# A change to a kernel

A Trainium2 kernel in raw Bass. Each change is traced through the code before it is run; then its result is given, and at the end why.

## The inputs

From the reference program:

~~~python
D_MODEL = 1024
BATCH = 1
SEQ = 512
DEPTH = 1
HEAD_DIM = 64
NSA_HEADS = 8
NSA_KV_HEADS = 2
NSA_GROUP = NSA_HEADS // NSA_KV_HEADS
SB_HEADS = 8
CMP_LEN = 32
CMP_STRIDE = 16
CMP_HIDDEN = 256
SEL_LEN = 64
SEL_TOPK = 4
WINDOW = 512
Q_BLOCK = 128
N_BUCKETS = 32
MAX_DISTANCE = 128
D_FF = 4 * D_MODEL
EPS = 1e-6
NEG = -1e30
FORCE_BONUS = 1e4
NSA_Q_W = NSA_HEADS * HEAD_DIM
NSA_KV_W = NSA_KV_HEADS * HEAD_DIM
SB_W = SB_HEADS * HEAD_DIM
SPLITS = (NSA_Q_W, 6 * NSA_KV_W, 3 * NSA_HEADS, 3 * SB_W, 2 * D_MODEL)
IN_COLS = sum(SPLITS)
kernel_name = 'hybrid_nsa_stickbreaking_block'
_drawn_inputs = setup_inputs
def setup_inputs(seed: int = 0) -> dict:
    key = jax.random.key(seed)
    ks = jax.random.split(key, 20)
    def nrm(k, shape, scale):
        return jax.random.normal(k, shape, jnp.float32) * scale
    flat_in = CMP_LEN * HEAD_DIM
    return {
        'x': nrm(ks[0], (BATCH, SEQ, D_MODEL), 1.0),
        'norm_attn': 1.0 + nrm(ks[1], (DEPTH, D_MODEL), 0.1),
        'w_in': nrm(ks[2], (DEPTH, D_MODEL, IN_COLS), D_MODEL ** -0.5),
        'rel_bias': nrm(ks[3], (N_BUCKETS, NSA_HEADS), 0.5),
        'cmp_k_pe': nrm(ks[4], (DEPTH, CMP_LEN, HEAD_DIM), 0.1),
        'cmp_k_w1': nrm(ks[5], (DEPTH, flat_in, CMP_HIDDEN), flat_in ** -0.5),
        'cmp_k_b1': nrm(ks[6], (DEPTH, CMP_HIDDEN), 0.02),
        'cmp_k_w2': nrm(ks[7], (DEPTH, CMP_HIDDEN, HEAD_DIM), CMP_HIDDEN ** -0.5),
        'cmp_v_pe': nrm(ks[8], (DEPTH, CMP_LEN, HEAD_DIM), 0.1),
        'cmp_v_w1': nrm(ks[9], (DEPTH, flat_in, CMP_HIDDEN), flat_in ** -0.5),
        'cmp_v_b1': nrm(ks[10], (DEPTH, CMP_HIDDEN), 0.02),
        'cmp_v_w2': nrm(ks[11], (DEPTH, CMP_HIDDEN, HEAD_DIM), CMP_HIDDEN ** -0.5),
        'w_up_nsa': nrm(ks[12], (DEPTH, NSA_Q_W, D_MODEL), NSA_Q_W ** -0.5),
        'w_up_sb': nrm(ks[13], (DEPTH, SB_W, D_MODEL), SB_W ** -0.5),
        'w_out': nrm(ks[14], (DEPTH, D_MODEL, D_MODEL), D_MODEL ** -0.5),
        'norm_mlp': 1.0 + nrm(ks[15], (DEPTH, D_MODEL), 0.1),
        'w_ff1': nrm(ks[16], (DEPTH, D_MODEL, D_FF), D_MODEL ** -0.5),
        'w_ff2': nrm(ks[17], (DEPTH, D_FF, D_MODEL), D_FF ** -0.5),
        'norm_final': 1.0 + nrm(ks[18], (D_MODEL,), 0.1),
    }
def setup_inputs(seed=0):
    import zlib
    import numpy as np
    out = dict(_drawn_inputs(seed))
    spreads = {}
    factors = {'cmp_k_pe': 24.838, 'cmp_k_b1': 64.0, 'cmp_v_pe': 3.828, 'cmp_v_b1': 8.0}
    for name, (base, spread) in spreads.items():
        noise = np.random.default_rng([zlib.crc32(name.encode()), seed]).standard_normal(out[name].shape)
        drawn = base * np.exp(spread * noise) if base else spread * noise
        out[name] = __import__('jax').numpy.asarray(drawn.astype(out[name].dtype))
    for name, factor in factors.items():
        out[name] = (out[name] * factor).astype(out[name].dtype)
    return out
~~~

## The kernel

This version passes the check below. Parts that the changes do not touch are left out, as marked.

~~~python
import math
from contextlib import ExitStack
import numpy as np
import concourse.bass as bass
from concourse import mybir
F32 = mybir.dt.float32
F32R = mybir.dt.float32r
BF16 = mybir.dt.bfloat16
U32 = mybir.dt.uint32
ALU = mybir.AluOpType
ACT = mybir.ActivationFunctionType
AX = mybir.AxisListType
P = 128
T = 512
D = 1024
KT = D // P
RT = T // P
DH = 64
H = 8
G = 2
HG = H // G
PAIRS = 4
CL, CS = 32, 16
NC = (T - CL) // CS + 1
CM = 256
CI = CL * DH // P
NB = T // 64
TOPK = 4
BUCKETS = 32
FT = 4 * D // P
QF = 4
EPS = 1e-6
BIG = 1e30
FORCE = 1e4
P_CK, P_CV, P_V, P_KS, P_KW, P_QN = 0, 1, 2, 4, 5, 6
P_SV, P_SQK, P_GM = 10, 14, 22
P_UP = P_GM + 16
P_OUT = P_UP + 8
P_FF = P_OUT + 8
FF_ORDER = [(1, 0), (1, 1), (2, 0), (1, 2), (2, 1), (1, 3), (2, 2), (2, 3)]
NPANEL = P_FF + 8 * len(FF_ORDER)
RING = 4
GM_IN_ATT = 12
GM_SB = 4
UNITS = PAIRS * 2 * G * RT
SB_BEFORE = [24] + [12] * 7
SB_BEHIND = [12] + [0] * 7
NS_PRODUCTS = [0, 0, 24] + [0, 3, 2, 3, 3, 2, 3, 3, 2, 3] * 6 + [0]
def bank_plan():
    order = [(("pan", 0), 0), (("pan", 1), 1), (("v", 0), 2), ("rms", 5), (("v", 1), 3), ("vec0", 6), ("vec1", 7),
             ("rcol", 4), ("gn", 7), (("pan", 4), 0), (("pan", 5), 1), ("dt", 6),
             (("hid", 0), 5), (("pan", 6), 0), (("hid", 1), 6), (("pan", 7), 1), ("hidT", 4),
             (("pan", 8), 0), ("kcvc", 7), (("pan", 9), 1)]
    sv = [(("sv", i), 2 + i % 2) for i in range(4)]
    cs = [[(("cs", r, g), 4 + g) for g in range(G)] for r in range(RT)]
    ct = [(("ct", r), 6 + r % 2) for r in range(RT)]
    order += [sv[0], sv[1], *cs[0], sv[2], sv[3], *cs[1]]
    for i in range(8):
        order.append((("pan", P_SQK + i), i % 2))
        if i in (0, 2, 4, 6):
            order.append(ct[i // 2])
        if i in (1, 3):
            order += cs[2 + i // 2]
    order += [(("z", h, i), 3 * (h % 2) + i) for h in range(H) for i in range(3)]
    order += [(("osb", p), 6) for p in range(PAIRS)]
    order += [(("gm", i), 7) for i in range(GM_IN_ATT)]
    order += [(("s", u), u % 3) for u in range(UNITS)]
    order += [(("t", u), 3 + u % 2) for u in range(UNITS)]
    order += [(("ons", p), 5) for p in range(PAIRS)]
    order += [(("gm", i), 7 - i % 2) for i in range(GM_IN_ATT, 16)]
    for n in range(KT):
        order += [(("up0", n), 2 * (n % 2)), (("up1", n), 2 * (n % 2) + 1)]
    order += [(("out", n), 4 + n % 2) for n in range(KT)]
    order += [("rms2", 6)]
    for s, (which, q) in enumerate(FF_ORDER):
        order += [(("ff", s, n), n % 4 if which == 1 else 4 + n % 2) for n in range(8)]
    order += [("rms3", 7)]
    seen, use = {}, {}
    for name, b in order:
        assert name not in use, name
        use[name] = (b, seen.get(b, 0))
        seen[b] = seen.get(b, 0) + 1
    return use
USE = bank_plan()
# ... lines 85 to 98 left out
def unit(u):
    run, r = divmod(u, RT)
    p, bg = divmod(run, 2 * G)
    return p, bg // G, bg % G, r, run
def block_kernel(nc, xT, panels, w_gn, norms, rel_bias, pe, w1, b1, w2, onehot, cst, outT):
    with ExitStack() as ctx:
        top = [nc.sbuf_base + (-nc.sbuf_base) % 64]
        fence = ctx.enter_context(nc.sbuf_tensor("arena", [P, (nc.sbuf_usable_end - top[0] - 256) // 4], F32))
        limit = nc.sbuf_usable_end
        def place(name, shape, dt=F32, at=None):
            size = int(np.prod(shape[1:])) * (2 if dt == BF16 else 4)
            size += (-size) % 64
            start = top[0] if at is None else at
            if at is None:
                top[0] += size
            assert start + size <= limit, (name, start + size - limit)
            return nc.alloc_sbuf_tensor_at(name, shape, dt, offset=start)
        def sem(name):
            return ctx.enter_context(nc.semaphore(name))
# ... lines 118 to 120 left out
        rstd_b = place("rstd_b", [P, T])
        tmp = place("tmp", [P, 2, T])
        ones = place("ones", [P, P])
# ... lines 124 to 127 left out
        hh = place("hh", [P, KT, T], F32R)
        hl = place("hl", [P, KT, T], F32R)
        at_q = top[0]
        qn_h = place("qn_h", [P, PAIRS, T], F32R)
        qn_l = place("qn_l", [P, PAIRS, T], F32R)
        kn_h = place("kn_h", [P, 2, T], F32R)
        kn_l = place("kn_l", [P, 2, T], F32R)
        at_sbq = top[0]
# ... lines 136 to 141 left out
        sv = place("sv", [P, RT, H * DH])
# ... lines 143 to 145 left out
        at_gm = top[0]
        gm = place("gm", [P, GM_IN_ATT, T])
        small = top[0]
        ident = place("ident", [P, P])
# ... lines 150 to 158 left out
        rcol = place("rcol", [P, RT])
        gate = place("gate", [P, RT, H, 3])
        dmat = place("dmat", [P, H, 56])
        kc_h = place("kc_h", [P, 32], F32R)
        kc_l = place("kc_l", [P, 32], F32R)
        vc = place("vc", [P, G, DH])
        maskT = place("maskT", [2 * NB, 2, P], BF16)
        nmin = place("nmin", [P, 4])
# ... lines 167 to 173 left out
        bm = [place(f"bm{i}", [P, CI, G * NC], at=at_gm + 8192 + 4096 * i) for i in range(2)]
        oneh = place("oneh", [BUCKETS + 1, 2 * T], at=at_gm + 16384)
        vec = place("vec", [H, 2 * T], at=at_gm + 20480)
        hid = place("hid", [G * NC, 2, CM], at=at_gm + 16384)
        hidTk = place("hidTk", [P, 2, G, 32], at=at_gm + 18432)
        hidTv = place("hidTv", [P, 2, G, 4, 32], at=at_gm + 18944)
        kc32 = place("kc32", [P, 32], at=at_gm + 20992)
        c_t = place("c_t", [P, H, NC], at=at_gm + 8192)
        c_p = place("c_p", [P, 2, H, 32], at=at_gm + 9216)
        c_g = place("c_g", [P, 2, H, 32], at=at_gm + 11264)
# ... lines 184 to 191 left out
        w1s = [place("w1k", [P, CI, CM], at=at_g), place("w1v", [P, CI, CM], at=at_sbk)]
        sqt = place("sqt", [P, 2, T], at=at_sbq)
        sqs = place("sqs", [P, T], at=at_sbq + 4096)
        dts = place("dts", [55, H, P], at=at_sbq + 6144)
        relx = place("relx", [BUCKETS + 1, H], at=at_sbq + 10240)
        pes = place("pes", [P, 2, CI], at=at_sbq + 10304)
        b1s = place("b1s", [1, 2, CM], at=at_sbq + 10496)
        w2k = place("w2k", [P, 2, 2, DH], at=at_sbq + 12544)
        w2v = place("w2v", [P, 2, DH], at=at_sbq + 13568)
        cstb = place("cstb", [P, 2 * P + 2 * T], at=at_sbv)
        gns = place("gns", [P, KT, 3 * H], at=at_sbv + 5632)
        gn_h = place("gn_h", [P, KT, 3 * H], F32R, at=at_sbv + 6400)
        gn_l = place("gn_l", [P, KT, 3 * H], F32R, at=at_sbv + 7168)
        KOFF = [0, T, 2 * T, T + 3 * P]
        KLEN = [T - P * k for k in range(RT)]
        SBW = 2 * T + 2 * P
# ... lines 208 to 222 left out
        bank = [ctx.enter_context(nc.psum_tensor(f"bank{i}", [P, T], F32)) for i in range(8)]
        full = [sem(f"bank{i}_full") for i in range(8)]
        free = [sem(f"bank{i}_free") for i in range(8)]
        def claim(eng, name):
            b, n = USE[name]
            if n:
                eng.wait_ge(free[b], n)
            return bank[b]
        def filled(ins, name):
            ins.then_inc(full[USE[name][0]], 1)
        def result(eng, name):
            b, n = USE[name]
            eng.wait_ge(full[b], n + 1)
            return bank[b]
        def emptied(ins, name):
            ins.then_inc(free[USE[name][0]], 1)
        def stored(eng, name):
            b, n = USE[name]
            eng.wait_ge(free[b], n + 1)
        x_in = [sem(f"x_in{i}") for i in range(KT)]
        small_in, cst_in, gn_in, cmp_in = sem("norms_in"), sem("constants_in"), sem("gate_weights_in"), sem("cmp_weights_in")
        vec_out, dt_in, x2_in = sem("bias_out"), sem("bias_rows_in"), [sem("cmp_k_tokens_in"), sem("cmp_v_tokens_in")]
# ... lines 245 to 249 left out
        rst, gn_split, gate_st = sem("rstd_ready"), sem("gate_weights_split"), sem("branch_gate_steps")
        t_hi, t_lo = sem("tmp_hi"), sem("tmp_lo")
        bm_done, kc_cp, kc_split = sem("block_matrices"), sem("kc_copied"), sem("kc_split")
# ... lines 253 to 261 left out
        vf = nc.dram_tensor("bias_by_distance", [H, 2 * T], F32, kind="Internal").ap()
        def gate_tile(i):
            return gm[:, i, :] if i < GM_IN_ATT else gm2[:, i - GM_IN_ATT, :]
        SB_A = [(0, 0, T), (1, T, 2 * T), (2, 2 * T, SBW)]
        def stick_pv_done(eng, h):
            if h % 2:
                result(eng, ("osb", h // 2))
            else:
                eng.wait_ge(pv_sb, h // 2 + 1)
        def sparse_pv_done(eng, run):
            p, bg = divmod(run, 2 * G)
            if bg == 2 * G - 1:
                result(eng, ("ons", p))
            else:
                eng.wait_ge(s_pv, (2 * G - 1) * p + bg + 1)
        block = ctx.enter_context(nc.Block())
        @block.sync
        def _(sp):
            def panel(p):
                if p >= RING:
                    sp.wait_ge(w_lo, p - RING + 1)
                sp.dma_start(wraw[p % RING][:], panels[p].rearrange("p (k m) -> p k m", k=8)).then_inc(w_in[p % RING], 16)
            panel(0)
            for k in range(KT):
# ... lines 286 to 291 left out
            sp.dma_start(oneh[:], onehot).then_inc(cst_in, 16)
            sp.dma_start(ident[:], cst[:, 2 * P + 2 * T:3 * P + 2 * T]).then_inc(cst_in, 16)
            sp.dma_start(gns[:], w_gn).then_inc(gn_in, 16)
            sp.dma_start(pes[:], pe).then_inc(cmp_in, 16)
            sp.dma_start(b1s[:], b1).then_inc(cmp_in, 16)
            sp.dma_start(w2k[:, :, 0, :], w2[0]).then_inc(cmp_in, 16)
            sp.dma_start(w2k[:, :, 1, :], w2[0]).then_inc(cmp_in, 16)
            sp.dma_start(w2v[:], w2[1]).then_inc(cmp_in, 16)
            for i in range(2):
                sp.dma_start(w1s[i][:], w1[i]).then_inc(cmp_in, 16)
            sp.dma_start(cstb[:], cst[:, 0:2 * P + 2 * T]).then_inc(cst_in, 16)
            sp.dma_start(tables[:], cst[:, 3 * P + 2 * T:]).then_inc(cst_in, 16)
            for p in range(RING, NPANEL):
                panel(p)
                if p == P_GM + GM_SB + 3:
                    stick_pv_done(sp, H - 1)
                    sp.dma_start(hank[:], bass.AP(vf.tensor, 3 * P, [[1, P], [2 * T, H], [1, T]])).then_inc(hank_in, 16)
                if p == P_UP + 2:
                    sparse_pv_done(sp, 4 * PAIRS - 1)
# ... lines 311 to 316 left out
        def _(pool):
            for p in range(NPANEL):
                s = p % RING
                pool.wait_ge(w_hi, p + 1)
                nc.gpsimd.tensor_tensor(wlo[:, s], wraw[s][:], whi[:, s].bitcast(F32), ALU.subtract).then_inc(w_lo, 1)
        @block.scalar
        def _(act):
            A = nc.scalar.activation
            def exp_and_ln():
                nc.scalar.preload_act_table_set("natural_log_exp_and_others")
            exp_and_ln()
            act.dma_start(nrm[:], norms).then_inc(small_in, 16)
            def split(p):
                s = p % RING
                act.wait_ge(w_in[s], 16 * (p // RING + 1))
                if p >= RING:
                    result(act, panel_product(p - RING))
                A(whi[:, s], wraw[s][:], ACT.Copy).then_inc(w_hi, 1)
            act.wait_ge(small_in, 16)
            split(0)
            for k in range(KT):
                act.wait_ge(x_in[k], 16)
                A(hh[:, k], xs[:, k], ACT.Copy, scale=nrm[:, 0, k:k + 1]).then_inc(h_hi, 1)
                if k == 1:
                    split(1)
# ... lines 342 to 350 left out
            stored(act, "rms")
            A(rstd_b[:], rstd_b[:], ACT.Exp, scale=-0.5).then_inc(rst, 1)
            act.wait_ge(gn_in, 16)
            A(gn_h[:], gns[:], ACT.Copy).then_inc(gn_split, 1)
            stored(act, "vec0")
            stored(act, "vec1")
            act.dma_start(vf, vec[:]).then_inc(vec_out, 16)
            act.wait_ge(vec_out, 16)
            act.dma_start(dts[:], bass.AP(vf.tensor, 0, [[16, 55], [2 * T, H], [1, P]])).then_inc(dt_in, 16)
            nt = [0]
            def round_tmp(p, dst):
                stored(act, ("pan", p))
                A(dst, tmp[:, nt[0] % 2], ACT.Copy).then_inc(t_hi, 1)
                nt[0] += 1
            def cmp_exp(r):
                act.wait_ge(c_sub, r + 1)
                A(c_p[:, r % 2, :, 0:NC], c_t[:], ACT.Exp, scale=-1.0).then_inc(c_exp, 1)
            for i in range(2):
                split(4 + i)
                stored(act, ("pan", i))
                for g in range(G):
                    src = ckv[64 * g:64 * g + 64, i, :]
                    act.dma_start(x2[i][0:64, g, :], src).then_inc(x2_in[i], 16)
                    act.dma_start(x2[i][64:128, g, 0:T - 1], src[:, 1:T]).then_inc(x2_in[i], 16)
            stored(act, "gn")
            A(gate[:], gate[:], ACT.Exp, scale=-1.0).then_inc(gate_st, 1)
            split(6)
            split(7)
            split(8)
# ... lines 380 to 382 left out
            for j in range(PAIRS):
                split(P_QN + j + RING)
                round_tmp(P_QN + j, qn_h[:, j])
                if j in (0, 1):
                    ps = result(act, ("hid", j))
                    emptied(A(hid[:, j], ps[0:G * NC, 0:CM], ACT.Gelu_apprx_tanh), ("hid", j))
            exp_and_ln()
            act.wait_ge(kc_cp, 2)
            A(kc_h[:], kc32[:], ACT.Copy).then_inc(kc_split, 1)
            split(14)
            split(15)
# ... lines 394 to 403 left out
            def stick_weights(h):
                act.wait_ge(c_acc, h + 1)
                act.wait_ge(zlo, h + 1)
                for i, lo, hi in SB_A:
                    emptied(A(ew[h % 2][:, lo:hi], bank[3 * (h % 2) + i][:, 0:hi - lo], ACT.Exp), ("z", h, i))
            def stick_out_high(p):
                A(sq_h[:, p], result(act, ("osb", p))[:], ACT.Copy).then_inc(o_hi, 1)
            for h in range(H):
# ... lines 412 to 414 left out
                act.wait_ge(zc, 3 * h + 3)
                A(w[:], w[:], ACT.Exp).then_inc(ze, 1)
                act.wait_ge(ze, h + 1)
                A(w[:], w[:], ACT.Ln, bias=onec[:], scale=1.0).then_inc(zl, 1)
                if h:
                    stick_weights(h - 1)
# ... lines 421 to 426 left out
            for i in range(UNITS + 5):
# ... lines 428 to 446 left out
                if i >= 16 and i % 16 == 4:
                    p = i // 16 - 1
                    A(qn_h[:, p], result(act, ("ons", p))[:], ACT.Copy).then_inc(o_hi, 1)
            for i in range(16):
                j = i // 2 + 8 * (i % 2)
# ... lines 452 to 458 left out
            for n in range(KT):
                split(P_UP + n + RING)
                act.wait_ge(mxs, n + 1)
                A(hh[:, n], mx[2 * (n % 2)][:], ACT.Copy).then_inc(m_hi, 1)
            for n in range(KT):
                split(P_OUT + n + RING)
# ... lines 465 to 467 left out
                A(tmp[:, n % 2], x_res[:, n], ACT.Square).then_inc(x_sq, 1)
                A(h2h[:, n], x_res[:, n], ACT.Copy, scale=nrm[:, 1, n:n + 1]).then_inc(h2hi, 1)
            ps = result(act, "rms2")
            emptied(A(rstd_b[:], ps[:], ACT.Ln, bias=epsc[:], scale=1.0 / D), "rms2")
            stored(act, "rms2")
            A(rstd_b[:], rstd_b[:], ACT.Exp, scale=-1.0).then_inc(rs2, 1)
            nr = 0
            for s, (which, q) in enumerate(FF_ORDER):
# ... lines 476 to 493 left out
            stored(act, "rms3")
            A(tmp[:, 0], tmp[:, 0], ACT.Exp, scale=-0.5).then_inc(rs3, 1)
        @block.vector
        def _(dve):
            V = nc.vector
# ... lines 499 to 502 left out
            for k in range(KT):
                dve.wait_ge(h_hi, k + 1)
                V.scalar_tensor_tensor(out=hl[:, k], in0=xs[:, k], scalar=nrm[:, 0, k:k + 1], in1=hh[:, k].bitcast(F32),
                                       op0=ALU.mult, op1=ALU.subtract).then_inc(h_lo, 1)
            for k in range(KT):
                dve.wait_ge(sq_done, k + 1)
                if k == 0:
                    V.tensor_copy(sqs[:], sqt[:, 0]).then_inc(sqs_done, 1)
                else:
                    dve.wait_ge(sqs_done, k)
                    V.tensor_tensor(sqs[:], sqs[:], sqt[:, k % 2], ALU.add).then_inc(sqs_done, 1)
            dve.wait_ge(gn_split, 1)
            V.tensor_tensor(gn_l[:], gns[:], gn_h[:].bitcast(F32), ALU.subtract).then_inc(gn_split, 1)
            for i in range(2):
                ps = result(dve, f"vec{i}")
# ... lines 518 to 521 left out
                emptied(V.tensor_tensor(ckv[:, i], ps[:], rstd_b[:], ALU.mult), ("pan", i))
# ... lines 523 to 526 left out
            def values(name, i, dst, width):
                ps = result(dve, name)
                for a in range(2):
                    r = 2 * i + a
                    ins = V.tensor_scalar(dst[r], ps[:, width * a:width * a + width], rcol[:, r:r + 1], None, ALU.mult)
                emptied(ins, name)
            for i in range(2):
                values(("v", i), i, [nv[:, r].rearrange("p a b -> p (a b)") for r in range(RT)], 2 * P)
            ps = result(dve, "gn")
            for r in range(RT):
                ins = V.tensor_scalar(gate[:, r].rearrange("p h b -> p (h b)"), ps[:, 32 * r:32 * r + 24], rcol[:, r:r + 1],
                                      -80.0, ALU.mult, ALU.max)
            emptied(ins, "gn")
            dve.wait_ge(gate_st, 1)
            V.tensor_scalar(gate[:], gate[:], 1.0, None, ALU.add).then_inc(gate_st, 1)
            dve.wait_ge(gate_st, 2)
            V.reciprocal(gate[:], gate[:]).then_inc(gate_st, 1)
            dve.wait_ge(cst_in, 16 * 5)
            V.tensor_copy(negtri[:], cstb[:, 0:P]).then_inc(cast_done, 1)
            V.tensor_scalar(negones[:], ident[:], 0.0, -1.0, ALU.mult, ALU.add).then_inc(cast_done, 1)
            V.tensor_copy(diag_bf[:], cstb[:, P:2 * P]).then_inc(cast_done, 1)
            V.tensor_copy(ident_bf[:], ident[:]).then_inc(cast_done, 1)
            V.tensor_copy(blk_bf[:], cstb[0:2 * NB, 2 * P:2 * P + 2 * T].rearrange("p (g t) -> p g t", g=G)).then_inc(cast_done, 1)
            dve.wait_ge(cmp_in, 16 * 7)
            V.memset(hidTk[:], 0.0).then_inc(bm_done, 1)
            V.memset(hidTv[:], 0.0).then_inc(bm_done, 1)
            for i in range(2):
                dve.wait_ge(x2_in[i], 16 * 4)
                for g in range(G):
# ... lines 556 to 558 left out
                    V.tensor_tensor(bm[i][:, :, NC * g:NC * g + NC], view,
                                    pes[:, i, :].unsqueeze(2).to_broadcast([P, CI, NC]), ALU.add).then_inc(bm_done, 1)
            ps = result(dve, "dt")
            emptied(V.tensor_copy(dmat[:, :, 0:55], ps[:, 0:H * 56].rearrange("p (h m) -> p h m", h=H)[:, :, 0:55]), "dt")
            nt = [0]
            def evac(name, scale, lo, hi):
                i = nt[0]
                nt[0] += 1
                ps = result(dve, name)
                if i >= 2:
                    dve.wait_ge(t_lo, i - 1)
                ins = V.scalar_tensor_tensor(out=tmp[:, i % 2], in0=ps[:], scalar=scale, in1=rstd_b[:],
                                             op0=ALU.mult, op1=ALU.mult)
                emptied(ins, name)
                dve.wait_ge(t_hi, i + 1)
                V.tensor_tensor(lo, tmp[:, i % 2], hi.bitcast(F32), ALU.subtract).then_inc(t_lo, 1)
            evac(("pan", P_KS), 1.0, kn_l[:, 1], kn_h[:, 1])
            evac(("pan", P_KW), 1.0, kn_l[:, 0], kn_h[:, 0])
            evac(("pan", 6), -DH ** -0.5, qn_l[:, 0], qn_h[:, 0])
            evac(("pan", 7), -DH ** -0.5, qn_l[:, 1], qn_h[:, 1])
            ps = result(dve, "hidT")
            hk, hv = (ps[:, 124 * i:124 * i + 124].rearrange("p (m g c) -> p m g c", m=2, g=G) for i in range(2))
            V.tensor_copy(hidTk[:, :, :, 0:NC], hk)
            for m in range(2):
                for g in range(G):
                    ins = V.tensor_copy(hidTv[:, m, g, :, 0:NC], hv[:, m, g, :].unsqueeze(1).to_broadcast([P, 4, NC]))
            emptied(ins, "hidT")
            evac(("pan", 8), -DH ** -0.5, qn_l[:, 2], qn_h[:, 2])
            ps = result(dve, "kcvc")
            V.tensor_copy(kc32[0:64, :], ps[0:64, 0:32]).then_inc(kc_cp, 1)
            V.tensor_copy(kc32[64:128, :], ps[64:128, 32:64]).then_inc(kc_cp, 1)
            emptied(V.tensor_copy(vc[:], ps[:, 64:192].rearrange("p (g d) -> p g d", g=G)), "kcvc")
            evac(("pan", 9), -DH ** -0.5, qn_l[:, 3], qn_h[:, 3])
            dve.wait_ge(kc_split, 1)
            V.tensor_tensor(kc_l[:], kc32[:], kc_h[:].bitcast(F32), ALU.subtract).then_inc(kc_split, 1)
            def cmp_scores(r):
                dview = dmat[:, :, 30 + 8 * r - NC + 1:30 + 8 * r + 1][:, :, ::-1]
                if r:
                    dve.wait_ge(c_exp, r)
                for g in range(G):
                    hs = slice(HG * g, HG * g + HG)
                    ps = result(dve, ("cs", r, g))[:, 0:HG * 32].rearrange("p (h c) -> p h c", h=HG)
                    emptied(V.tensor_tensor(c_t[:, hs], ps[:, :, 0:NC], dview[:, hs], ALU.add), ("cs", r, g))
                for g in range(G):
                    stored(dve, ("cs", r, g))
                V.tensor_reduce(c_m[:, 0, :], c_t[:], AX.X, ALU.min).then_inc(c_min, 1)
                dve.wait_ge(c_min, r + 1)
                V.tensor_tensor(c_t[:], c_t[:], c_m[:, 0, :].unsqueeze(2).to_broadcast([P, H, NC]), ALU.subtract).then_inc(c_sub, 1)
            sel = [0]
            def step(ins):
                sel[0] += 1
                ins.then_inc(c_link, 1)
                dve.wait_ge(c_link, sel[0])
            def cmp_probs(r):
# ... lines 613 to 619 left out
                if r >= 2:
                    ct_read(r - 2)
                V.tensor_tensor(pg[:, :, 0:NC], pr[:, :, 0:NC], gate[:, r, :, 0].unsqueeze(2).to_broadcast([P, H, NC]), ALU.mult).then_inc(c_pready, 1)
                if r < 2:
                    return
# ... lines 625 to 637 left out
                step(V.tensor_reduce(c_k[:], c_e[:], AX.X, ALU.max))
                V.tensor_scalar(c_k[:], c_k[:], -BIG, BIG, ALU.mult, ALU.add).then_inc(c_pready, 1)
            def ct_read(r):
                ps = result(dve, ("ct", r))
                ins = V.tensor_copy(pct[:, :, P * r:P * r + P], ps[:, 0:2 * P].rearrange("p (g t) -> p g t", g=G))
                if r >= 2:
                    ins = V.tensor_copy(maskT[:, r - 2, :], ps[0:2 * NB, 2 * P:3 * P])
                emptied(ins, ("ct", r))
# ... lines 646 to 648 left out
            def sb_values(i):
                values(("sv", i), i % 2, [sv[:, r, 2 * P * (i // 2):2 * P * (i // 2) + 2 * P] for r in range(RT)], 2 * P)
# ... lines 651 to 671 left out
            def gate_logit(i):
                if i == GM_SB:
                    stick_pv_done(dve, H - 1)
                emptied(V.tensor_tensor(gate_tile(i), result(dve, ("gm", i))[:], rstd_b[:], ALU.mult), ("gm", i))
            def o_low(name, hi, lo, n):
                ps = result(dve, name)
                dve.wait_ge(o_hi, n + 1)
                emptied(V.tensor_tensor(lo, ps[:], hi.bitcast(F32), ALU.subtract), name)
# ... lines 680 to 741 left out
            def add_sq(n, sq, acc, got, done):
                dve.wait_ge(got, n + 1)
                if n == 0:
                    V.tensor_copy(acc, sq).then_inc(done, 1)
                else:
                    dve.wait_ge(done, n)
                    V.tensor_tensor(acc, acc, sq, ALU.add).then_inc(done, 1)
# ... lines 749 to 758 left out
            for s, (which, q) in enumerate(FF_ORDER):
                for n in range(8):
                    name = ("ff", s, n)
                    ps = result(dve, name)
                    if which == 1:
                        t = tmp[:, nr % 2]
                        if nr >= 2:
                            dve.wait_ge(r_lo, nr - 1)
                        V.tensor_scalar(t, ps[:], 0.0, None, ALU.max).then_inc(r_pos, 1)
                        dve.wait_ge(r_pos, nr + 1)
                        emptied(V.tensor_tensor(t, ps[:], t, ALU.mult), name)
                        stored(dve, name)
                        V.tensor_tensor(t, t, rstd_b[:], ALU.mult).then_inc(r_sc, 1)
                        dve.wait_ge(r_hi, nr + 1)
                        V.tensor_tensor(r_l[q % 2][:, n], t, r_h[q % 2][:, n].bitcast(F32), ALU.subtract).then_inc(r_lo, 1)
# ... lines 774 to 780 left out
            for n in range(KT):
                V.scalar_tensor_tensor(out=x_res[:, n], in0=x_res[:, n], scalar=nrm[:, 2, n:n + 1], in1=tmp[:, 0],
                                       op0=ALU.mult, op1=ALU.mult).then_inc(y_fin, 1)
        @block.tensor
        def _(pe_):
            M = nc.tensor.matmul
            def three(out, lh, ll, rh, rl, start, stop, **kw):
                M(out, ll, rh, start=start, stop=False, **kw)
                M(out, lh, rl, start=False, stop=False, **kw)
                return M(out, lh, rh, start=False, stop=stop, **kw)
            def panel(p, name, xh, xl, first=0, last=24, ready=None):
                s = p % RING
                b = bank[USE[name][0]]
                for m in range(first, last):
                    k, a = divmod(m, 3)
                    if m == 0:
                        claim(pe_, name)
                        pe_.wait_ge(w_lo, p + 1)
                    if ready and a == 0:
                        pe_.wait_ge(ready, k + 1)
                    lhs = (wlo if a == 0 else whi)[:, s, k, :]
                    ins = M(b[:], lhs, (xl if a == 1 else xh)[:, k, :], start=(m == 0), stop=(m == 23))
                    if m == 23:
                        filled(ins, name)
# ... lines 805 to 843 left out
            filled(ins, "rcol")
            b = claim(pe_, "gn")
            pe_.wait_ge(gn_split, 2)
            for r in range(RT):
                for k in range(KT):
                    ins = three(b[:, 32 * r:32 * r + 24], hh[:, k, P * r:P * r + P], hl[:, k, P * r:P * r + P],
                                gn_h[:, k, :], gn_l[:, k, :], k == 0, k == KT - 1)
            filled(ins, "gn")
            panel(4, ("pan", 4), hh, hl)
            panel(5, ("pan", 5), hh, hl)
            b = claim(pe_, "dt")
            pe_.wait_ge(dt_in, 16)
            for h in range(H):
                ins = nc.tensor.transpose(b[:, 56 * h:56 * h + 55], dts[:, h, :], ident[0:55, 0:55])
            filled(ins, "dt")
            def hidden(i):
                b = claim(pe_, ("hid", i))
                pe_.wait_ge(bm_done, 2 + 2 * (i + 1))
                pe_.wait_ge(cmp_in, 16 * 7)
                for c in range(CI):
                    M(b[0:G * NC, 0:CM], bm[i][:, c, :], w1s[i][:, c, :], start=(c == 0), stop=False)
                filled(M(b[0:G * NC, 0:CM], ones[0:1, 0:G * NC], b1s[0:1, i, :], start=False, stop=True), ("hid", i))
            hidden(0)
            panel(6, ("pan", 6), hh, hl)
            hidden(1)
            panel(7, ("pan", 7), hh, hl)
            b = claim(pe_, "hidT")
            for i in range(2):
                stored(pe_, ("hid", i))
                for m in range(2):
                    ins = nc.tensor.transpose(b[:, 124 * i + 62 * m:124 * i + 62 * m + 62], hid[:, i, P * m:P * m + P], ident[0:62, 0:62])
            filled(ins, "hidT")
            panel(8, ("pan", 8), hh, hl)
            b = claim(pe_, "kcvc")
            stored(pe_, "hidT")
            for m in range(2):
                M(b[:, 0:64], w2k[:, m].rearrange("p a d -> p (a d)"), hidTk[:, m].rearrange("p g c -> p (g c)"),
                  start=(m == 0), stop=(m == 1))
# ... lines 882 to 888 left out
            def cmp_scores(r):
                pe_.wait_ge(kc_split, 2)
                pe_.wait_ge(t_lo, 6)
                for g in range(G):
                    b = claim(pe_, ("cs", r, g))
                    a = slice(64 * g, 64 * g + 64)
                    for j in range(HG):
                        ins = three(b[:, 32 * j:32 * j + 32], qn_h[a, j, P * r:P * r + P], qn_l[a, j, P * r:P * r + P],
                                    kc_h[a], kc_l[a], True, True)
                    filled(ins, ("cs", r, g))
            def cmp_transpose(r):
                b = claim(pe_, ("ct", r))
                pe_.wait_ge(c_pready, [1, 2, 4, 6][r])
                for g in range(G):
                    ins = nc.tensor.transpose(b[:, P * g:P * g + P], c_g[:, r % 2, HG * g:HG * g + HG, :].rearrange("p j c -> p (j c)"), ident[:])
                if r >= 2:
                    ins = nc.tensor.transpose(b[0:2 * NB, 2 * P:3 * P], c_k[:].rearrange("p g n -> p (g n)"), ident[:])
                filled(ins, ("ct", r))
# ... lines 907 to 916 left out
            def gate_products(first, count):
                while count:
                    i, m = divmod(first, 24)
                    n = min(count, 24 - m)
                    panel(P_GM + i, ("gm", i), hh, hl, m, m + n)
                    first, count = first + n, count - n
# ... lines 923 to 936 left out
            def stick_sums(h):
                b = 3 * (h % 2)
                pe_.wait_ge(zlo, h + 1)
                for k in range(RT):
                    for j in range(k, RT):
                        c = KOFF[k] % T + P * (j - k)
                        o = bank[b + KOFF[k] // T][:, c:c + KLEN[j]]
                        w = negtri if j == k else negones
                        for part in (sp_l, sp_h):
                            ins = M(o, w[:], part[h % 2][:, KOFF[j]:KOFF[j] + KLEN[j]], start=False, stop=False, skip_group_check=True)
                ins.then_inc(c_acc, 1)
# ... lines 948 to 977 left out
            def scores(u):
                p, br, g, r, run = unit(u)
                a, n = slice(64 * g, 64 * g + 64), P * (r + 1)
                b = bank[USE[("s", u)][0]]
                claim(pe_, ("s", u))
                masked = br == 1 and r >= 2
                ins = three(b[:, 0:n], qn_h[a, p, P * r:P * r + P], qn_l[a, p, P * r:P * r + P],
                            kn_h[a, br, 0:n], kn_l[a, br, 0:n], True, not masked)
                if masked:
                    stored(pe_, ("ct", r))
                    ins = M(b[:, 0:n], maskT[:, r - 2, :], blk_bf[:, g, 0:n], start=False, stop=True)
                filled(ins, ("s", u))
            def turn(u):
                p, br, g, r, run = unit(u)
                b = bank[USE[("t", u)][0]]
                claim(pe_, ("t", u))
                pe_.wait_ge(s_nrm, u + 1)
                for k in range(r + 1):
                    ins = nc.tensor.transpose(b[:, P * k:P * k + P], ns[u % 4][:, P * k:P * k + P], ident[:])
                filled(ins, ("t", u))
# ... lines 998 to 1055 left out
def bucket(n):
    exact = BUCKETS // 2
    if n < exact:
        return n
    return min(BUCKETS - 1, exact + int(math.log(n / exact) / math.log(128 / exact) * (BUCKETS - exact)))
def constants():
    onehot = np.zeros((BUCKETS + 1, 2 * T), np.float32)
    for y in range(2 * T):
        d = y - (T - 1)
        if d < 0:
            onehot[BUCKETS, y] = 1.0
        else:
            onehot[bucket(d), y] = -1.0
    cst = np.zeros((P, 1433), np.float32)
    i, j = np.arange(P)[:, None], np.arange(P)[None, :]
    cst[:, 0:P] = np.where(i >= j, -1.0, 0.0)
    cst[:, P:2 * P] = np.where(i >= j, -BIG, 0.0)
    for g in range(G):
        for n in range(NB):
            cst[NB * g + n, 2 * P + T * g + 64 * n:2 * P + T * g + 64 * n + 64] = 1.0
    cst[:, 1280:1408] = np.eye(P)
    for r in range(2):
        own = (P * (r + 2) + np.arange(P)) // 64
        n = np.arange(NB)[None, :]
        add = np.where((n == own[:, None]) | (n == 0), FORCE, np.where(n <= own[:, None], 0.0, -FORCE))
        cst[:, 1408 + NB * r:1408 + NB * r + NB] = add
    cst[:, 1424] = np.arange(P) >= CL - 1
    cst[:, 1425:1433] = np.arange(NB)
    return onehot, cst
def kernel(**inputs):
# ... lines 1086 to 1089 left out
    order = np.concatenate([np.arange(64) + 64 * h for j in range(PAIRS) for h in (j, j + HG)])
    kv = 512
    def cols(m):
        n = m.shape[1] // P
        return m.reshape(KT, P, n, P).transpose(2, 1, 0, 3).reshape(n, P, KT * P)
    def kvc(i):
        return w_in[:, kv + P * i:kv + P * i + P]
# ... lines 1097 to 1113 left out
    two = ("cmp_k", "cmp_v")
    pe = np.stack([a[c + "_pe"][0].reshape(CI, P) for c in two]).transpose(2, 0, 1)
    w1 = np.stack([a[c + "_w1"][0].reshape(CI, P, CM).transpose(1, 0, 2) for c in two])
    b1 = np.stack([a[c + "_b1"][0] for c in two])[None]
    w2 = np.stack([a[c + "_w2"][0].reshape(2, P, DH).transpose(1, 0, 2) for c in two])
    xT = a["x"][0].T.reshape(KT, P, T).transpose(1, 0, 2)
    onehot, cst = constants()
# ... lines 1121 to 1124 left out
    args = [nc.dram_tensor(k, v.shape, mybir.dt.from_np(v.dtype), kind="ExternalInput").ap() for k, v in arrays.items()]
    args.append(nc.dram_tensor("out_0_dram", (P, KT, T), F32, kind="ExternalOutput").ap())
# ... lines 1127 to 1131 left out
~~~

## The check

Each version is built for the chip and then run in the instruction-level simulator with its race detector on. The run must end, and the outputs must be finite and agree with the reference within bounds. A version can fail by a data race, a semaphore race, a deadlock, NaN or inf, wrong values, a read of memory that it has not written, or a refusal by the build. The simulator fills memory that was never written with NaN and refuses most reads of bytes that still belong to an earlier tile. The race detector takes semaphore waits and drains, with what follows from them, as order. Queue order serves between TensorE's matmuls and transposes, except in the row-tile case below; on another engine it does not order a compute instruction's write after an earlier compute instruction's read, whatever the distance. It also counts as data races, when nothing orders them, two engines on one PSUM bank and 32-partition quadrant, reads included; two matmuls from different row tiles of one tiling mode into one bank and quadrant; and two Pool instructions in which different Q7 cores both read or both write the same 16 partitions, the cores being counted from each operand's start partition. A wait on an engine's compute instruction covers its earlier compute instructions. Most reads of SBUF or PSUM bytes last written under another tensor's name are refused, padding included.

## Change 1, to the kernel above

~~~diff
--- before.py
+++ after.py
@@ -48,19 +48,19 @@
 NS_PRODUCTS = [0, 0, 24] + [0, 3, 2, 3, 3, 2, 3, 3, 2, 3] * 6 + [0]
 def bank_plan():
     order = [(("pan", 0), 0), (("pan", 1), 1), (("v", 0), 2), ("rms", 5), (("v", 1), 3), ("vec0", 6), ("vec1", 7),
-             ("rcol", 4), ("gn", 7), (("pan", 4), 0), (("pan", 5), 1), ("dt", 6),
-             (("hid", 0), 5), (("pan", 6), 0), (("hid", 1), 6), (("pan", 7), 1), ("hidT", 4),
+             ("rcol", 4), ("gn", 7), (("pan", 4), 0), ("gnT", 3), (("pan", 5), 1), ("dt", 6),
+             (("hid", 0), 5), (("pan", 6), 0), (("hid", 1), 6), (("pan", 7), 1),
              (("pan", 8), 0), ("kcvc", 7), (("pan", 9), 1)]
     sv = [(("sv", i), 2 + i % 2) for i in range(4)]
-    cs = [[(("cs", r, g), 4 + g) for g in range(G)] for r in range(RT)]
+    cs = [(("cs", r), 4 + r % 2) for r in range(RT)]
     ct = [(("ct", r), 6 + r % 2) for r in range(RT)]
-    order += [sv[0], sv[1], *cs[0], sv[2], sv[3], *cs[1]]
+    order += [sv[0], sv[1], cs[0], sv[2], sv[3], cs[1]]
     for i in range(8):
         order.append((("pan", P_SQK + i), i % 2))
         if i in (0, 2, 4, 6):
             order.append(ct[i // 2])
         if i in (1, 3):
-            order += cs[2 + i // 2]
+            order.append(cs[2 + i // 2])
     order += [(("z", h, i), 3 * (h % 2) + i) for h in range(H) for i in range(3)]
     order += [(("osb", p), 6) for p in range(PAIRS)]
     order += [(("gm", i), 7) for i in range(GM_IN_ATT)]
@@ -159,8 +159,8 @@
         rcol = place("rcol", [P, RT])
         gate = place("gate", [P, RT, H, 3])
         dmat = place("dmat", [P, H, 56])
-        kc_h = place("kc_h", [P, 32], F32R)
-        kc_l = place("kc_l", [P, 32], F32R)
+        kc_h = place("kc_h", [P, 2 * 32], F32R)
+        kc_l = place("kc_l", [P, 2 * 32], F32R)
         vc = place("vc", [P, G, DH])
         maskT = place("maskT", [2 * NB, 2, P], BF16)
         nmin = place("nmin", [P, 4])
@@ -174,10 +174,10 @@
         bm = [place(f"bm{i}", [P, CI, G * NC], at=at_gm + 8192 + 4096 * i) for i in range(2)]
         oneh = place("oneh", [BUCKETS + 1, 2 * T], at=at_gm + 16384)
         vec = place("vec", [H, 2 * T], at=at_gm + 20480)
-        hid = place("hid", [G * NC, 2, CM], at=at_gm + 16384)
+        gsb = place("gsb", [3 * H, T], at=at_gm + 21504)
         hidTk = place("hidTk", [P, 2, G, 32], at=at_gm + 18432)
         hidTv = place("hidTv", [P, 2, G, 4, 32], at=at_gm + 18944)
-        kc32 = place("kc32", [P, 32], at=at_gm + 20992)
+        kc32 = place("kc32", [P, 2 * 32], at=at_gm + 20992)
         c_t = place("c_t", [P, H, NC], at=at_gm + 8192)
         c_p = place("c_p", [P, 2, H, 32], at=at_gm + 9216)
         c_g = place("c_g", [P, 2, H, 32], at=at_gm + 11264)
@@ -195,7 +195,7 @@
         dts = place("dts", [55, H, P], at=at_sbq + 6144)
         relx = place("relx", [BUCKETS + 1, H], at=at_sbq + 10240)
         pes = place("pes", [P, 2, CI], at=at_sbq + 10304)
-        b1s = place("b1s", [1, 2, CM], at=at_sbq + 10496)
+        b1s = place("b1s", [P, 2, 2], at=at_sbq + 10496)
         w2k = place("w2k", [P, 2, 2, DH], at=at_sbq + 12544)
         w2v = place("w2v", [P, 2, DH], at=at_sbq + 13568)
         cstb = place("cstb", [P, 2 * P + 2 * T], at=at_sbv)
@@ -297,11 +297,13 @@
             sp.dma_start(w2k[:, :, 0, :], w2[0]).then_inc(cmp_in, 16)
             sp.dma_start(w2k[:, :, 1, :], w2[0]).then_inc(cmp_in, 16)
             sp.dma_start(w2v[:], w2[1]).then_inc(cmp_in, 16)
+            panel(RING)
+            panel(RING + 1)
             for i in range(2):
                 sp.dma_start(w1s[i][:], w1[i]).then_inc(cmp_in, 16)
             sp.dma_start(cstb[:], cst[:, 0:2 * P + 2 * T]).then_inc(cst_in, 16)
             sp.dma_start(tables[:], cst[:, 3 * P + 2 * T:]).then_inc(cst_in, 16)
-            for p in range(RING, NPANEL):
+            for p in range(RING + 2, NPANEL):
                 panel(p)
                 if p == P_GM + GM_SB + 3:
                     stick_pv_done(sp, H - 1)
@@ -352,6 +354,8 @@
             A(rstd_b[:], rstd_b[:], ACT.Exp, scale=-0.5).then_inc(rst, 1)
             act.wait_ge(gn_in, 16)
             A(gn_h[:], gns[:], ACT.Copy).then_inc(gn_split, 1)
+            split(4)
+            split(5)
             stored(act, "vec0")
             stored(act, "vec1")
             act.dma_start(vf, vec[:]).then_inc(vec_out, 16)
@@ -366,14 +370,13 @@
                 act.wait_ge(c_sub, r + 1)
                 A(c_p[:, r % 2, :, 0:NC], c_t[:], ACT.Exp, scale=-1.0).then_inc(c_exp, 1)
             for i in range(2):
-                split(4 + i)
                 stored(act, ("pan", i))
                 for g in range(G):
                     src = ckv[64 * g:64 * g + 64, i, :]
                     act.dma_start(x2[i][0:64, g, :], src).then_inc(x2_in[i], 16)
                     act.dma_start(x2[i][64:128, g, 0:T - 1], src[:, 1:T]).then_inc(x2_in[i], 16)
-            stored(act, "gn")
-            A(gate[:], gate[:], ACT.Exp, scale=-1.0).then_inc(gate_st, 1)
+            ps = result(act, "gnT")
+            emptied(A(gate[:].rearrange("p r h b -> p (r h b)"), ps[:, 0:RT * 3 * H], ACT.Exp, scale=-1.0), "gnT")
             split(6)
             split(7)
             split(8)
@@ -385,9 +388,14 @@
                 round_tmp(P_QN + j, qn_h[:, j])
                 if j in (0, 1):
                     ps = result(act, ("hid", j))
-                    emptied(A(hid[:, j], ps[0:G * NC, 0:CM], ACT.Gelu_apprx_tanh), ("hid", j))
+                    act.wait_ge(bm_done, 2)
+                    for m in range(2):
+                        ins = A(*((hidTk[:, m, :, 0:NC], ps[:, 64 * m:64 * m + 62].rearrange("p (g c) -> p g c", g=G)) if j == 0 else
+                                  (hidTv[:, m, :, :, 0:NC], ps[:, 64 * m:64 * m + 62].rearrange("p (g c) -> p g c", g=G).unsqueeze(2).to_broadcast([P, G, 4, NC]))),
+                                ACT.Gelu_apprx_tanh, bias=b1s[:, j, m:m + 1])
+                    emptied(ins, ("hid", j))
             exp_and_ln()
-            act.wait_ge(kc_cp, 2)
+            act.wait_ge(kc_cp, 4)
             A(kc_h[:], kc32[:], ACT.Copy).then_inc(kc_split, 1)
             split(14)
             split(15)
@@ -533,11 +541,11 @@
             for i in range(2):
                 values(("v", i), i, [nv[:, r].rearrange("p a b -> p (a b)") for r in range(RT)], 2 * P)
             ps = result(dve, "gn")
-            for r in range(RT):
-                ins = V.tensor_scalar(gate[:, r].rearrange("p h b -> p (h b)"), ps[:, 32 * r:32 * r + 24], rcol[:, r:r + 1],
-                                      -80.0, ALU.mult, ALU.max)
-            emptied(ins, "gn")
+            ins = V.tensor_tensor(gsb[:], ps[0:3 * H, :], rstd_b[0:3 * H, :], ALU.mult)
+            ins.then_inc(gate_st, 1)
             dve.wait_ge(gate_st, 1)
+            emptied(V.tensor_scalar(gsb[:], gsb[:], -80.0, None, ALU.max), "gn")
+            stored(dve, "gnT")
             V.tensor_scalar(gate[:], gate[:], 1.0, None, ALU.add).then_inc(gate_st, 1)
             dve.wait_ge(gate_st, 2)
             V.reciprocal(gate[:], gate[:]).then_inc(gate_st, 1)
@@ -576,17 +584,12 @@
             evac(("pan", P_KW), 1.0, kn_l[:, 0], kn_h[:, 0])
             evac(("pan", 6), -DH ** -0.5, qn_l[:, 0], qn_h[:, 0])
             evac(("pan", 7), -DH ** -0.5, qn_l[:, 1], qn_h[:, 1])
-            ps = result(dve, "hidT")
-            hk, hv = (ps[:, 124 * i:124 * i + 124].rearrange("p (m g c) -> p m g c", m=2, g=G) for i in range(2))
-            V.tensor_copy(hidTk[:, :, :, 0:NC], hk)
-            for m in range(2):
-                for g in range(G):
-                    ins = V.tensor_copy(hidTv[:, m, g, :, 0:NC], hv[:, m, g, :].unsqueeze(1).to_broadcast([P, 4, NC]))
-            emptied(ins, "hidT")
             evac(("pan", 8), -DH ** -0.5, qn_l[:, 2], qn_h[:, 2])
             ps = result(dve, "kcvc")
-            V.tensor_copy(kc32[0:64, :], ps[0:64, 0:32]).then_inc(kc_cp, 1)
-            V.tensor_copy(kc32[64:128, :], ps[64:128, 32:64]).then_inc(kc_cp, 1)
+            for g in range(G):
+                a = slice(64 * g, 64 * g + 64)
+                V.tensor_copy(kc32[a, 32 * g:32 * g + 32], ps[a, 32 * g:32 * g + 32]).then_inc(kc_cp, 1)
+                V.memset(kc32[a, 32 - 32 * g:64 - 32 * g], 0.0).then_inc(kc_cp, 1)
             emptied(V.tensor_copy(vc[:], ps[:, 64:192].rearrange("p (g d) -> p g d", g=G)), "kcvc")
             evac(("pan", 9), -DH ** -0.5, qn_l[:, 3], qn_h[:, 3])
             dve.wait_ge(kc_split, 1)
@@ -595,12 +598,10 @@
                 dview = dmat[:, :, 30 + 8 * r - NC + 1:30 + 8 * r + 1][:, :, ::-1]
                 if r:
                     dve.wait_ge(c_exp, r)
-                for g in range(G):
-                    hs = slice(HG * g, HG * g + HG)
-                    ps = result(dve, ("cs", r, g))[:, 0:HG * 32].rearrange("p (h c) -> p h c", h=HG)
-                    emptied(V.tensor_tensor(c_t[:, hs], ps[:, :, 0:NC], dview[:, hs], ALU.add), ("cs", r, g))
-                for g in range(G):
-                    stored(dve, ("cs", r, g))
+                ps = result(dve, ("cs", r))[:, 0:H * 32].rearrange("p (j g c) -> p g j c", j=HG, g=G)
+                emptied(V.tensor_tensor(c_t[:].rearrange("p (g j) c -> p g j c", g=G), ps[:, :, :, 0:NC],
+                                        dview.rearrange("p (g j) c -> p g j c", g=G), ALU.add), ("cs", r))
+                stored(dve, ("cs", r))
                 V.tensor_reduce(c_m[:, 0, :], c_t[:], AX.X, ALU.min).then_inc(c_min, 1)
                 dve.wait_ge(c_min, r + 1)
                 V.tensor_tensor(c_t[:], c_t[:], c_m[:, 0, :].unsqueeze(2).to_broadcast([P, H, NC]), ALU.subtract).then_inc(c_sub, 1)
@@ -844,12 +845,15 @@
             filled(ins, "rcol")
             b = claim(pe_, "gn")
             pe_.wait_ge(gn_split, 2)
-            for r in range(RT):
-                for k in range(KT):
-                    ins = three(b[:, 32 * r:32 * r + 24], hh[:, k, P * r:P * r + P], hl[:, k, P * r:P * r + P],
-                                gn_h[:, k, :], gn_l[:, k, :], k == 0, k == KT - 1)
+            for k in range(KT):
+                ins = three(b[0:3 * H, :], gn_h[:, k, :], gn_l[:, k, :], hh[:, k, :], hl[:, k, :], k == 0, k == KT - 1)
             filled(ins, "gn")
             panel(4, ("pan", 4), hh, hl)
+            b = claim(pe_, "gnT")
+            stored(pe_, "gn")
+            for r in range(RT):
+                ins = nc.tensor.transpose(b[:, 3 * H * r:3 * H * r + 3 * H], gsb[:, P * r:P * r + P], ident[0:3 * H, 0:3 * H])
+            filled(ins, "gnT")
             panel(5, ("pan", 5), hh, hl)
             b = claim(pe_, "dt")
             pe_.wait_ge(dt_in, 16)
@@ -860,22 +864,18 @@
                 b = claim(pe_, ("hid", i))
                 pe_.wait_ge(bm_done, 2 + 2 * (i + 1))
                 pe_.wait_ge(cmp_in, 16 * 7)
-                for c in range(CI):
-                    M(b[0:G * NC, 0:CM], bm[i][:, c, :], w1s[i][:, c, :], start=(c == 0), stop=False)
-                filled(M(b[0:G * NC, 0:CM], ones[0:1, 0:G * NC], b1s[0:1, i, :], start=False, stop=True), ("hid", i))
+                for m in range(2):
+                    for c in range(CI):
+                        ins = M(b[:, 64 * m:64 * m + G * NC], w1s[i][:, c, P * m:P * m + P], bm[i][:, c, :], start=(c == 0), stop=(c == CI - 1))
+                filled(ins, ("hid", i))
             hidden(0)
             panel(6, ("pan", 6), hh, hl)
             hidden(1)
             panel(7, ("pan", 7), hh, hl)
-            b = claim(pe_, "hidT")
+            panel(8, ("pan", 8), hh, hl)
+            b = claim(pe_, "kcvc")
             for i in range(2):
                 stored(pe_, ("hid", i))
-                for m in range(2):
-                    ins = nc.tensor.transpose(b[:, 124 * i + 62 * m:124 * i + 62 * m + 62], hid[:, i, P * m:P * m + P], ident[0:62, 0:62])
-            filled(ins, "hidT")
-            panel(8, ("pan", 8), hh, hl)
-            b = claim(pe_, "kcvc")
-            stored(pe_, "hidT")
             for m in range(2):
                 M(b[:, 0:64], w2k[:, m].rearrange("p a d -> p (a d)"), hidTk[:, m].rearrange("p g c -> p (g c)"),
                   start=(m == 0), stop=(m == 1))
@@ -889,13 +889,11 @@
             def cmp_scores(r):
                 pe_.wait_ge(kc_split, 2)
                 pe_.wait_ge(t_lo, 6)
-                for g in range(G):
-                    b = claim(pe_, ("cs", r, g))
-                    a = slice(64 * g, 64 * g + 64)
-                    for j in range(HG):
-                        ins = three(b[:, 32 * j:32 * j + 32], qn_h[a, j, P * r:P * r + P], qn_l[a, j, P * r:P * r + P],
-                                    kc_h[a], kc_l[a], True, True)
-                    filled(ins, ("cs", r, g))
+                b = claim(pe_, ("cs", r))
+                for j in range(HG):
+                    ins = three(b[:, 64 * j:64 * j + 64], qn_h[:, j, P * r:P * r + P], qn_l[:, j, P * r:P * r + P],
+                                kc_h[:], kc_l[:], True, True)
+                filled(ins, ("cs", r))
             def cmp_transpose(r):
                 b = claim(pe_, ("ct", r))
                 pe_.wait_ge(c_pready, [1, 2, 4, 6][r])
@@ -1114,7 +1112,7 @@
     two = ("cmp_k", "cmp_v")
     pe = np.stack([a[c + "_pe"][0].reshape(CI, P) for c in two]).transpose(2, 0, 1)
     w1 = np.stack([a[c + "_w1"][0].reshape(CI, P, CM).transpose(1, 0, 2) for c in two])
-    b1 = np.stack([a[c + "_b1"][0] for c in two])[None]
+    b1 = np.stack([a[c + "_b1"][0].reshape(2, P).T for c in two]).transpose(1, 0, 2)
     w2 = np.stack([a[c + "_w2"][0].reshape(2, P, DH).transpose(1, 0, 2) for c in two])
     xT = a["x"][0].T.reshape(KT, P, T).transpose(1, 0, 2)
     onehot, cst = constants()
~~~

### Trace

1. Hunks in order.
   - `bank_plan`: `gnT` added on bank 3, `hidT` dropped from bank 4, `cs` reduced to one entry per r on bank `4 + r % 2`.
   - `kc_h`, `kc_l`, `kc32`: 32 columns become 64.
   - `hid` is removed. `gsb` [24, 512] is placed at `at_gm + 21504`. `b1s` becomes [P, 2, 2].
   - sync: `panel(4)` and `panel(5)` move ahead of the `w1s` loads.
   - scalar: `split(4)` and `split(5)` move before the `vec` store. The gate Exp reads PSUM `gnT`. The Gelu writes `hidTk`/`hidTv` with bias `b1s`. The `kc_cp` wait becomes 4.
   - vector: the gate logits go to `gsb`, the `hidT` copies go away, `kc32` is written block-diagonally, and `cs` is read in one instruction.
   - tensor: `gn` is transposed in form, `gnT`, `hidden`, `kcvc` and `cmp_scores` change. Host: `b1` is reordered.

2. Bank order. Bank 3 now has `v1` (use 0), `gnT` (use 1), `sv1` (use 2). `claim` of `gnT` waits `free[3] >= 1`, given by `values(("v", 1), ...)`, which the vector queue runs before it touches `gn`. Bank 4 has `rcol`, `cs0`, `cs2`; bank 5 has `rms`, `hid0`, `cs1`, `cs3`. The TensorE issue order keeps this order as far as it is printed. Counts follow `USE`, so no number is stale.

3. Moved panels: can sync and scalar block each other? `panel(4)` waits `w_lo >= 1` and `panel(5)` waits `w_lo >= 2`. Those come from the Pool after `split(0)` and `split(1)`, whose panel and `x` loads are already issued. `split(4)` needs `w_in[0] >= 32` and the product of panel 0; `split(5)` needs that of panel 1. Both products need `h_hi`, `h_lo` and `w_lo`, all earlier on their queues. The `w1s`, `cstb` and `tables` loads come later but are first needed at `cmp_in` 112 and `cst_in` 80. No cycle.

4. `gsb` bytes. `gsb` takes 512 × 4 = 2048 bytes from 21504, so 21504 to 23552, on partitions 0 to 23. Neighbours at `at_gm`: `oneh` 16384–20480, `hidTk` 18432–18944, `hidTv` 18944–20992, `kc32` 20992–21248 with 64 columns. `vec` is [8, 1024] at 20480, so 20480 to 24576 on partitions 0 to 7. `gsb` therefore lies on `vec` columns 256 to 767 on partitions 0 to 7. Is `vec` finished when `gsb` is written?

5. The reader of `vec` is `act.dma_start(vf, vec[:]).then_inc(vec_out, 16)`, a DMA over all of `vec`. The writer is `ins = V.tensor_tensor(gsb[:], ps[0:3 * H, :], rstd_b[0:3 * H, :], ALU.mult)`. For order, the vector queue would need a wait that follows `vec_out`. The only printed wait on `vec_out` is the scalar one straight after the store, before the `dts` load.
   - Vector side before the write: `gn_split >= 1`, `vec0`, `vec1`, `pan` 0 and 1, the `v` results, then `result(dve, "gn")`.
   - The scalar increments behind these are `rst` and `gn_split`, both issued before the `vec` store.
   - TensorE before `filled(ins, "gn")`: `gn_split >= 2`, `free[7] >= 1` from `vec1`, and the first panels' `w_lo` up to 4. None comes after the store. `dt_in`, the wait that carries `vec_out`, is taken after `panel(5)`, later than `gn`.
   - `panel(4)` also comes after `gn`, and its `w_lo >= 5` rests on `split(4)`, which now precedes the store anyway.

6. Could the unprinted lines supply the order? Lines 518–521, 523–526 on vector and 805–843 on tensor are left out. The first group must empty `vec0`/`vec1` and open the `ckv` loop; the second must fill `rcol`. In the earlier version the first vector write into `vec`'s bytes was `kc32` at 20992, after `result(dve, "kcvc")`, which TensorE reaches only after `pe_.wait_ge(dt_in, 16)`. So that version needed no early wait on `vec_out`, and the change adds none. `hid` ended at 18432 and never touched `vec`. On the printed lines the write has no order after the DMA's read. The added `split(4)` and `split(5)` push the DMA later still, toward the write; a DMA also takes about 2 µs to complete, as the Trainium skill states in "DMA: Bandwidth & Descriptors".

7. Rest of the gate path. The in-place max waits `gate_st >= 1`; TensorE waits `stored(pe_, "gn")`, which is that max. The transposes have K = 24 with `ident[0:24, 0:24]` and write columns 24r to 24r+24, the last 72 to 96. The Exp reads 96 columns into `gate` in order (r, h, b). `gate_st` reaches 1, 2, 3. Each wait has its step.

8. Hidden layer. `bm_done` 2 covers both memsets before the Gelu writes. Each half m runs 16 chunks, start at c = 0, stop at 15, at columns 0–62 and 64–126; the second start clears only `has_written` bits, as "PSUM — Partial Sum Buffer" in the Trainium skill describes, and the first group is complete. Scalar reads `b1s` after `result` of `hid`, and TensorE had waited `cmp_in` 112. Host `b1[p, j, m]` equals bias element 128m + p. `hidTv` broadcasts to [P, G, 4, NC], matching its slice. `kcvc` waits for both `hid` evacuations.

9. `kc32`: g = 0 copies columns 0–32 and clears 32–64 on partitions 0–63; g = 1 copies 32–64 and clears 0–32 on partitions 64–127. All bytes are written, with four increments, and scalar waits 4. The K = 128 product gives head j in 64j to 64j+32 and head j+4 in the next 32. The view `p (j g c) -> p g j c` matches `c_t` as `(g j)`, with three free dims. `t_lo >= 6` covers 2 key and 4 query tiles. Values hold.

10. Weighing. Banks, counts and numbers close. The standing fault is `gsb` on top of `vec`: a vector write with no wait linking it after the scalar queue's DMA read. Between this DMA's read and the vector write the race detector accepts only semaphore waits and drains, with what follows from them, so the overlap is expected to be reported whatever the actual timing. The residual doubt is an unprinted wait near `rcol`. Forecast: a data race.

Verdict before the run: it fails with a data race (chance of passing: 15 in 100).

### Result

The version failed with a data race.

~~~text
RaceCondition: Single-core race (core 0)
WRITE(gsb_101) without proper synchronization with prior op READ(vec_100) that updates bias_out to 16, but this WRITE only waited on bias_out >= 0. The prior op is SDMA packets on HWDGE queue of Activation (qActDynamicHW) engines 0,1,2,3,4,5,6,7 (#1 on engine 0).
Prior Instruction I-729 : ACT DMACopy wait:S[bank7_free]>=1 out=[dt.float32@bias_by_distance_set:[[1024, 8], [1, 1024]]] in=[dt.float32@vec_100_set:[[1024, 8], [1, 1024]]] queue=qActDynamicHW mode=Copy oob_is_err=True cce_op=AluOpType.bypass single_packet=False ant_dge_precooked=True  update:S[bias_out]+=16
Current Instruction I-1804 : DVE TensorTensor wait:S[bank7_full]>=2 out=[dt.float32@gsb_101_set:[[512, 24], [1, 512]]] in=[dt.float32@bank7_set:[[512, 24], [1, 512]], dt.float32@rstd_b_55_set:[[512, 24], [1, 512]]] op=AluOpType.mult  update:S[branch_gate_steps]++1
~~~

## Trying a fix

Step 5 found it: WRITE(gsb_101) is the vector `tensor_tensor`, READ(vec_100) the scalar store that raises `bias_out` to 16, and the write counts 0 of that. Vector must wait for `vec_out` 16. `hidTv` and `kc32` lie on `vec` too, but follow `stored(dve, "gnT")`.

~~~diff
--- before.py
+++ after.py
@@ -542,4 +542,5 @@
                 values(("v", i), i, [nv[:, r].rearrange("p a b -> p (a b)") for r in range(RT)], 2 * P)
             ps = result(dve, "gn")
+            dve.wait_ge(vec_out, 16)
             ins = V.tensor_tensor(gsb[:], ps[0:3 * H, :], rstd_b[0:3 * H, :], ALU.mult)
             ins.then_inc(gate_st, 1)
~~~

The wait orders the `gsb` write after the whole store. It adds no increment and no bytes. The new risk is a cycle: the store needs `split(4)`, `split(5)`, `vec0` and `vec1`, and these rest on panel products 0 and 1 and on vector work before `gn`, so none appears. A second fault may remain behind the race, in `gnT`, whose order after the `ident` load likely rests on unprinted lines, or in the new hidden-layer reads. A pass is likely. Chance of passing: 86 in 100.

The patched version passed the check.

The run confirms that the added wait removes the race and that the new order closes no cycle; the patched version was not run on a chip. The patch cures the fault with the order the write needed. It gives up the overlap with the `vec` store of the gate evacuation and of the TensorE work behind `stored(pe_, "gn")`, up to the wait on `dt_in`. The vector work after the evacuation waited for the store already, through `stored(dve, "gnT")`. The rest of the change passed only as a whole; no hunk was tested alone.

## Why change 1 failed

The deciding rule is the check's: between a DMA's read and a later write by an engine, only semaphore waits and drains, with what follows from them, count as order, so the write needs one that leads back to that DMA's completion. `result(dve, "gn")` leads back to TensorE work and to what that work waited for, and by the message none of it follows the store's completion.

Before the change, `dve.wait_ge(gate_st, 1)` supplied the order. It waited for the scalar Exp on `gate`, which the scalar queue issued after `act.wait_ge(vec_out, 16)`, and vector wrote `hidTv` and `kc32` over `vec` only after that. The change carries this order in `stored(dve, "gnT")`, which comes after the `gsb` write.

On a chip the hazard is real too: the Trainium skill says that engines run in parallel and that only the full DMA semaphore count shows completion. A late DMA could read gate logits into the bias table.

The trace in hindsight. Step 5 decided it, on the overlap worked out in step 4. Step 6 is false in "the first vector write into `vec`'s bytes was `kc32` at 20992": `V.memset(hidTv[:], 0.0)` comes earlier and covers 18944 to 20992, so 20480 to 20992 of `vec`. Its "needed no early wait on `vec_out`" misses that the earlier version had an indirect one, `dve.wait_ge(gate_st, 1)`, ahead of that memset. Step 5's list of scalar increments leaves out `h_hi` and `sq_done`, which vector also waits for and which also come before the store, so its conclusion holds. The doubt in step 10 about an unprinted wait near `rcol` is settled by the message's `bias_out >= 0`. The run of the patched version showed no second fault.

To carry over. When a new buffer is laid over an old one at a fixed offset, compare byte ranges with every buffer there, and check that a wait or drain before an engine's first write leads back to the end of every use of those bytes that may still be running, such as a DMA that reads the old buffer, especially when the write now comes ahead of the wait that used to give that order.
